# A change to a kernel

A Trainium2 kernel in Tile. Each change is traced through the code before it is run; then its result is given, and at the end why.

## The inputs

From the reference program:

~~~python
D_MODEL = 1024
BATCH = 1
SEQ = 1024
DEPTH = 1
DEC_BATCH = 1
DEC_SEQ = 64
PAST_LEN = 128
CHUNK = 64
PLE_DIM = 256
N_HEADS = 8
QK_NOPE = 64
QK_ROPE = 32
QK_DIM = QK_NOPE + QK_ROPE
V_DIM = 64
Q_LORA = 256
KV_LORA = 256
ROPE_THETA = 10000.0
ATTN_SCALE = QK_DIM ** -0.5
CONV_DIM = 512
CONV_W = 3
N_GROUPS = 4
EXPERTS_PER_GROUP = 8
N_EXPERTS = N_GROUPS * EXPERTS_PER_GROUP
TOP_K = 2
EXPERT_HIDDEN = 256
MOE_BLOCK = 128
Q_BLOCK = 128
EPS = 1e-6
IN_COLS = Q_LORA + KV_LORA + QK_ROPE + 3 * CONV_DIM + 2 * D_MODEL
kernel_name = "mla_shortconv_gated_hier_moe_stream_step"
_drawn_inputs = setup_inputs
def setup_inputs(seed: int = 0) -> dict:
    key = jax.random.key(seed)
    ks = jax.random.split(key, 32)
    L = DEPTH
    return {
        "x_prompt": _normal(ks[0], (BATCH, SEQ, D_MODEL), 1.0),
        "x_sample": _normal(ks[1], (DEC_BATCH, DEC_SEQ, D_MODEL), 1.0),
        "cache_kv_latent": _normal(ks[2], (L, DEC_BATCH, PAST_LEN, KV_LORA), 1.0),
        "cache_k_rope": _normal(ks[3], (L, DEC_BATCH, PAST_LEN, QK_ROPE), 1.0),
        "state_conv": _normal(ks[4], (L, DEC_BATCH, CONV_W - 1, CONV_DIM), 1.0),
        "p_prompt": _normal(ks[5], (L, BATCH, SEQ, PLE_DIM), 1.0),
        "p_sample": _normal(ks[6], (L, DEC_BATCH, DEC_SEQ, PLE_DIM), 1.0),
        "g_mix": _gain(ks[7], (L, D_MODEL)),
        "w_in": _normal(ks[8], (L, D_MODEL, IN_COLS), D_MODEL ** -0.5),
        "g_cq": _gain(ks[9], (L, Q_LORA)),
        "w_uq": _normal(ks[10], (L, Q_LORA, N_HEADS * QK_DIM), Q_LORA ** -0.5),
        "g_qn": _gain(ks[11], (L, QK_NOPE)),
        "g_qr": _gain(ks[12], (L, QK_ROPE)),
        "g_ckv": _gain(ks[13], (L, KV_LORA)),
        "w_ukv": _normal(ks[14], (L, KV_LORA, N_HEADS * (QK_NOPE + V_DIM)), KV_LORA ** -0.5),
        "g_kn": _gain(ks[15], (L, QK_NOPE)),
        "g_kr": _gain(ks[16], (L, QK_ROPE)),
        "w_oa": _normal(ks[17], (L, N_HEADS * V_DIM, D_MODEL), (N_HEADS * V_DIM) ** -0.5),
        "conv_w": _normal(ks[18], (L, CONV_W, CONV_DIM), CONV_W ** -0.5),
        "w_oc": _normal(ks[19], (L, CONV_DIM, D_MODEL), CONV_DIM ** -0.5),
        "w_o": _normal(ks[20], (L, D_MODEL, D_MODEL), D_MODEL ** -0.5),
        "g_ffn": _gain(ks[21], (L, D_MODEL)),
        "w_rg": _normal(ks[22], (L, D_MODEL, N_GROUPS), D_MODEL ** -0.5),
        "b_rg": _normal(ks[23], (L, N_GROUPS), 0.01),
        "w_re": _normal(ks[24], (L, D_MODEL, N_EXPERTS), D_MODEL ** -0.5),
        "b_re": _normal(ks[25], (L, N_EXPERTS), 0.01),
        "w1": _normal(ks[26], (L, N_EXPERTS, D_MODEL, EXPERT_HIDDEN), D_MODEL ** -0.5),
        "w3": _normal(ks[27], (L, N_EXPERTS, D_MODEL, EXPERT_HIDDEN), D_MODEL ** -0.5),
        "w2": _normal(ks[28], (L, N_EXPERTS, EXPERT_HIDDEN, D_MODEL), EXPERT_HIDDEN ** -0.5),
        "g_ple": _gain(ks[29], (L, D_MODEL)),
        "w_pg": _normal(ks[30], (L, D_MODEL, D_MODEL), D_MODEL ** -0.5),
        "w_ple": _normal(ks[31], (L, PLE_DIM, D_MODEL), PLE_DIM ** -0.5),
    }
def setup_inputs(seed=0):
    import zlib
    import numpy as np
    out = dict(_drawn_inputs(seed))
    spreads = {}
    factors = {'g_cq': 5.894,
     'g_qn': 7.779,
     'g_qr': 18.011,
     'g_kn': 5.203,
     'b_rg': 13.626,
     'g_ple': 7.122,
     'b_re': 3.454}
    for name, (base, spread) in spreads.items():
        noise = np.random.default_rng([zlib.crc32(name.encode()), seed]).standard_normal(out[name].shape)
        drawn = base * np.exp(spread * noise) if base else spread * noise
        out[name] = __import__('jax').numpy.asarray(drawn.astype(out[name].dtype))
    for name, factor in factors.items():
        out[name] = (out[name] * factor).astype(out[name].dtype)
    return out
~~~

## The kernel

This version passes the check below. Parts that the changes do not touch are left out, as marked.

~~~python
from contextlib import ExitStack
import concourse.bass as bass
import concourse.tile as tile
from concourse import mybir
from concourse._compat import with_exitstack
F32 = mybir.dt.float32
F32R = mybir.dt.float32r
BF16 = mybir.dt.bfloat16
I32 = mybir.dt.int32
AF = mybir.ActivationFunctionType
OP = mybir.AluOpType
AX = mybir.AxisListType
# ... lines 13 to 17 left out
D = 1024
KD = 8
# ... lines 20 to 26 left out
TN = [128] * 8 + [64]
NE = 32
CAP = 96
# ... lines 30 to 33 left out
def body(ctx, tc, a):
    nc = tc.nc
    def pool(name, bufs=1, side=None, space=None):
# ... lines 37 to 61 left out
    def split(p, raw, shape, tag, bufs, eng=None):
# ... lines 63 to 67 left out
    def rstd(out, ss, scale, n):
        nc.gpsimd.tensor_scalar(out=out, in0=ss, scalar1=scale, scalar2=EPS, op0=OP.mult, op1=OP.add)
        nc.gpsimd.tensor_tensor(out=out, in0=out, in1=mhalf[:out.shape[0], :n], op=OP.pow)
    def rstd_c(out, ss, cvec, n):
        nc.gpsimd.tensor_tensor(out=out, in0=ss, in1=cvec, op=OP.mult)
        nc.gpsimd.tensor_scalar(out=out, in0=out, scalar1=1.0, scalar2=EPS, op0=OP.mult, op1=OP.add)
# ... lines 74 to 85 left out
    x1d = dram.tile([T, D], F32, name="x1d")
    h2d = dram.tile([T, D], F32, name="h2d")
    Yd = dram.tile([A2, D], F32, name="Yd")
# ... lines 89 to 108 left out
    def g_split(g):
        wsp[g] = split(wp, wraw.pop(g), [128, KD, 128], "w", 2)
# ... lines 111 to 128 left out
    def ev_x(ct):
# ... lines 130 to 134 left out
        def f(ps, o, n):
# ... lines 136 to 138 left out
            if o + n == T:
# ... lines 140 to 144 left out
                for k in (1, 2):
                    nc.vector.scalar_tensor_tensor(out=cv, in0=u[:, k:k + UW - 2], scalar=cw[:, ct, k:k + 1], in1=cv,
                                                   op0=OP.mult, op1=OP.add)
# ... lines 148 to 159 left out
    grow = xp.tile([1, D], F32, name="grow")
# ... lines 161 to 163 left out
    xt_, hx_, rs_ = {}, {}, {}
    def A0(i):
        xt_[i] = xp.tile([128, D], F32, name="xt", bufs=3)[:TN[i]]
        nc.sync.dma_start(xt_[i], a["x"][128 * i:128 * i + TN[i]])
    def A1(i):
        junk = xp.tile([128, D], F32, name="junk")[:TN[i]]
        ss = xp.tile([128, 1], F32, name="ss", bufs=3)[:TN[i]]
        nc.scalar.activation(junk, xt_[i], AF.Square, accum_out=ss)
        rs_[i] = xp.tile([128, 1], F32, name="rs", bufs=3)[:TN[i]]
        rstd(rs_[i], ss, 1.0 / D, 1)
    hb_ = {}
    def B(i):
        hx = xp.tile([128, D], F32, name="hx", bufs=2)[:TN[i]]
        for b in range(2):
            c = slice(512 * b, 512 * b + 512)
            nc.vector.scalar_tensor_tensor(out=hx[:, c], in0=xt_[i][:, c], scalar=rs_[i], in1=gbk[b][:TN[i]],
                                           op0=OP.mult, op1=OP.mult)
        xt_.pop(i)
        hx_[i] = hx
    def Tr(i):
        hb_[i] = []
        for b in range(2):
            ps = bank()
            for j in range(4):
                k = 4 * b + j
                n = TN[i]
                nc.tensor.transpose(ps[:, 128 * j:128 * j + n], hx_[i][:, 128 * k:128 * k + 128], ident[:n, :n])
            hb_[i].append(ps)
        hx_.pop(i)
    def C(i):
        c0, n = 128 * i, TN[i]
# ... lines 195 to 232 left out
    xs_.close()
# ... lines 234 to 246 left out
    def open_gate():
        cs_.close()
# ... lines 249 to 263 left out
    def ev_y(d):
        gm = gm_t.pop(d)
# ... lines 266 to 289 left out
    def job_split(j):
# ... lines 291 to 293 left out
        if kind == "y":
            wsp["y", d] = split(gs_["p"], wraw.pop(("y", d)), [128, 4, 128], "woc", 1)
# ... lines 296 to 300 left out
    for j, (kind, d, g) in enumerate(jobs):
# ... lines 302 to 305 left out
        w = wsp.pop(("y", d) if kind == "y" else g)
# ... lines 307 to 330 left out
    gs_["s"].close()
    ws.close()
    zs.close()
# ... lines 334 to 363 left out
    def L_mm(i):
        p1, p2 = bank(), bank()
        for p, c in ((p1, slice(0, 256)), (p2, slice(256, 544))):
# ... lines 367 to 375 left out
    def fold(ps, tmp):
        nc.scalar.copy(tmp[0:64], ps[64:128])
        nc.vector.tensor_tensor(out=ps[0:64], in0=ps[0:64], in1=tmp[0:64], op=OP.add)
    def L_stat(i):
        p1, p2 = st3[i]
        ss = lp.tile([128, 3], F32, name="ss3", bufs=2)
# ... lines 382 to 386 left out
        nc.scalar.activation(cq, p1[:, 0:256], AF.Square, accum_out=ss[:, 0:1])
        nc.scalar.activation(ltk[:, 0:256], p2[:, 0:256], AF.Square, accum_out=ss[:, 1:2])
        nc.scalar.activation(ltk[:, 256:288], p2[:, 256:288], AF.Square, accum_out=ss[:, 2:3])
        rs = lp.tile([128, 3], F32, name="rs3", bufs=2)
        rstd_c(rs, ss, cnorm[:, 16:19], 3)
        st3[i] += [rs, cq, ltk]
    def L_norm(i):
        p1, p2, rs, cq, ltk = st3[i]
        c0, n = 128 * i, TN[i]
# ... lines 396 to 403 left out
        nc.vector.tensor_tensor(out=ltk[:, 272:288], in0=tk[:, 1, 0:16], in1=tk[:, 0, 16:32], op=OP.add)
# ... lines 405 to 414 left out
    def L_ev(i):
        ps, ps2 = st3.pop(i)
        c0, n = 128 * i, TN[i]
# ... lines 418 to 434 left out
    def q_a(i):
        xh, xl = cqT.pop(i)
        qn = hwp.tile([128, NH, 96], F32, name="qn")
        ss = hwp.tile([128, 16], F32, name="ssq")
        ps2 = [bank(), bank()]
        for b in range(2):
# ... lines 441 to 448 left out
            nc.scalar.activation(qn[:, 4 * b:4 * b + 4].rearrange("p h c -> p (h c)"), ps2[b][:, :384], AF.Square)
        nc.vector.tensor_reduce(out=ss[:, 0:8], in_=qn[:, :, 0:64], axis=AX.X, op=OP.add)
        nc.vector.tensor_reduce(out=ss[:, 8:16], in_=qn[:, :, 64:96], axis=AX.X, op=OP.add)
        rs = hwp.tile([128, 16], F32, name="rsq")
        rstd_c(rs, ss, cnorm[:, 0:16], 16)
        st4["q", i] = (ps2, rs, qn)
    def q_b(i):
        ps2, rs, qn = st4.pop(("q", i))
# ... lines 457 to 468 left out
        nc.vector.tensor_tensor(out=qn[:, :, 80:96], in0=tt[:, 1, :, 0:16], in1=tt[:, 0, :, 16:32], op=OP.add)
        nc.sync.dma_start(qnd[i // 4][:, :, i % 4].rearrange("q p c -> p q c"), qn.rearrange("p (q t) c -> p q (t c)", t=2))
    def kv_a(i):
        xh, xl = latT.pop(i)
# ... lines 473 to 484 left out
        nc.scalar.activation(kn.rearrange("p h c -> p (h c)"), p2[0], AF.Square)
        ss = hwp.tile([128, 8], F32, name="ssk")
        nc.vector.tensor_reduce(out=ss, in_=kn, axis=AX.X, op=OP.add)
        rs = hwp.tile([128, 8], F32, name="rsk")
        rstd(rs, ss, 1.0 / 64, 8)
# ... lines 490 to 497 left out
    def kv_b(i):
        p, rs, kn = st4.pop(("k", i))
# ... lines 500 to 521 left out
    def fg_ev(j, c):
# ... lines 523 to 525 left out
        nc.scalar.activation(g, fps.pop(j)[:, 0:n], AF.Tanh, scale=0.5)
        if j % 2:
            nc.vector.scalar_tensor_tensor(out=g, in0=g, scalar=1.0, in1=fw.pop(("y", j))[:, :n], op0=OP.add,
                                           op1=OP.mult)
        else:
            nc.vector.tensor_scalar(out=g, in0=g, scalar1=0.5, scalar2=0.5, op0=OP.mult, op1=OP.add)
# ... lines 532 to 538 left out
    def fill_n(n):
        for _ in range(n):
            if fill:
                fill.pop(0)()
# ... lines 543 to 561 left out
    for i in range(NT + 3):
# ... lines 563 to 565 left out
        if i == NT - 1:
            gs_["q"].close()
            hs.close()
# ... lines 569 to 598 left out
    psA.close()
    hws.close()
    us.close()
    lat.close()
# ... lines 603 to 645 left out
    def u_S(u):
# ... lines 647 to 652 left out
        q = slice(r0, r0 + 128)
        for c in range(nch):
            kk = slice(c0 + c * w, c0 + c * w + w)
# ... lines 656 to 663 left out
    def u_exp(u):
# ... lines 665 to 667 left out
        nc.scalar.activation(P[:, :nk].rearrange("p (c w) -> p c w", c=nch), s, AF.Exp, bias=nm, accum_out=sm)
# ... lines 669 to 675 left out
    def u_T(u):
        h, i = UN[u]
        P, nk, _ = un.pop(u)
# ... lines 679 to 703 left out
    def u_PV(u):
# ... lines 705 to 707 left out
        X = px.pop(u)
# ... lines 709 to 715 left out
        else:
            for t in range(i + 1):
                for j in range(2):
                    c = slice(128, 256) if t == i else slice(0, 256)
# ... lines 720 to 723 left out
    def u_out(h, po, c0, n):
        j, par = divmod(h, 2)
        g = slice(64 * par, 64 * par + 64)
        o = slice(64 - 64 * par, 128 - 64 * par)
        tmp = pp.tile([128, 256], F32, name="otmp", bufs=1)
        nc.scalar.copy(tmp[g, :n], po[o, :n])
        nc.vector.tensor_tensor(out=aT[j][g, c0:c0 + n], in0=tmp[g, :n], in1=po[g, :n], op=OP.add)
# ... lines 731 to 738 left out
    for u in range(-3, NU + 1):
        if 0 <= u < NU:
            u_T(u)
        if u + 3 < NU:
            h3, i3 = UN[u + 3]
            first = u == -3 or UN[u + 2][0] != h3
            if first:
                while todo:
                    todo.pop(0)()
# ... lines 748 to 757 left out
        if todo and u >= 0:
            todo.pop(0)()
# ... lines 760 to 765 left out
    pps.close()
    fill_n(999)
    qks.close()
    fgs.close()
    hbs.close()
    psS.close()
# ... lines 772 to 792 left out
    def e_load(e, js=range(6)):
        for j in js:
            r = slot(3 * EP[e % len(EP)][j // 3] + j % 3, [128, 1024], F32, "eraw")
            w_dma(r, a["we"][e, :, 1024 * j:1024 * j + 1024])
            eraw[e, j] = r
# ... lines 798 to 807 left out
    def y_split(d):
        st6["w", d] = split(yp, st6.pop(("r", d)), [128, 4, 128], "woa", 2)
    def y_ev(d, c, ps, o, n):
        mc, ga = st6["g", d, 0], st6["g", d, 1]
        g = ga[:, o:o + n]
        nc.vector.tensor_tensor(out=g, in0=g, in1=ps[:, :n], op=OP.mult)
        nc.gpsimd.tensor_tensor(out=g, in0=g, in1=mc[:, o:o + n], op=OP.add)
        for i in range(3 * c, 3 * c + 3):
            v = g[:, 128 * i - o:128 * i - o + TN[i]]
            h = mT[i][0][:, d, 0:TN[i]]
            hi(h, v)
            lo(mT[i][1][:, d] if i < 8 else mT[i][0][:, d, 64:], v, h)
    y_load(0)
    y_split(0)
    for o, n in MCH:
        for j in range(4):
            hi(aTh[j][:, o:o + n], aT[j][:, o:o + n])
            lo(aTl[j][:, o:o + n], aT[j][:, o:o + n], aTh[j][:, o:o + n])
    ats.close()
    lgp = ctx.enter_context(pool("lgp", side="right"))
    lg = lgp.tile([128, NT, 36], F32, name="lg")
    brt = lgp.tile([128, 36], F32, name="brt")
    gates = lgp.tile([128, 2, NT], F32, name="gates")
    gm = lgp.tile([128, NT], F32, name="gm")
    m1 = lgp.tile([128, NT, 4], F32, name="m1")
    m2 = lgp.tile([128, NT, 4], F32, name="m2")
    goh = lgp.tile([128, NT, 4], F32, name="goh")
    idx = lgp.tile([128, 2, NE], I32, name="idx")
    ovi = lgp.tile([1, 24], I32, name="ovi")
    c1 = lgp.tile([128, 164], F32, name="c1")
    c2 = lgp.tile([128, 5, NT], F32, name="c2")
    gplc = lgp.tile([128, KD], F32, name="gplc")
    M = lgp.tile([128, 2, NT, 32], BF16, name="M")
    rnk = lgp.tile([128, 2, NT], F32, name="rnk")
    slr = lgp.tile([128, 2, NT], F32, name="slr")
    mcf = lgp.tile([128, 32], BF16, name="mcf")
    trib = lgp.tile([128, 128], BF16, name="trib")
    oneb = lgp.tile([128, 128], BF16, name="oneb")
    nc.vector.memset(oneb, 1.0)
    nc.vector.memset(lg[:, NT - 1], 0.0)
    was, wap = opened("woA", side="right")
    wo = {}
    wos = {k: slot(q, [128, 2, 512], F32R, "wos") for k, q in ((0, 18), (1, 19), (2, 20), (3, 21), (4, 22), (5, 23), (7, 17))}
    def wo_get(k):
        wo[k] = []
        for b in range(2):
            v = load(wap, [128, 512], a["wo"][:, k, 512 * b:512 * b + 512], "wo", 2)
            if b == 0 and k in wos:
                h, l = wos[k][:, 0], wos[k][:, 1]
                hi(h, v)
                lo(l, v, h)
                wo[k].append((h, l))
            else:
                wo[k].append(split(wap, v, [128, 512], f"wo{k}{b}", 1))
    y_load(1)
    pend = None
    for d in range(8):
        w = st6.pop(("w", d))
        for ci, (o, n) in enumerate(MCH):
            ps = bank()
            for k in range(4):
                mm3(ps[:, :n], w[0][:, k], w[1][:, k], aTh[k][:, o:o + n], aTl[k][:, o:o + n], k == 0, k == 3)
            if pend:
                y_ev(*pend)
            pend = (d, ci, ps, o, n)
            if ci == 0 and d + 1 < 8:
                y_split(d + 1)
                if d + 2 < 8:
                    y_load(d + 2)
            if ci == 1 and d < 7:
                wo_get(d)
            if ci == 2 and d == 6:
                wo_get(7)
            if ci == 2 and d == 4:
                nc.sync.dma_start(brt, a["gsm"][:, 576:612].to_broadcast([128, 36]))
                nc.sync.dma_start(c1, a["rc"].to_broadcast([128, 164]))
                nc.sync.dma_start(c2, a["rt"])
                nc.sync.dma_start(gplc, a["gpleT"])
    y_ev(*pend)
    ys.close()
    fx2s = ExitStack()
    fx2.append(fx2s.enter_context(pool("flex2")))
# ... lines 890 to 896 stand in the diff
    o_load(0)
    o_load(1)
    wr = xp2.tile([128, KD, 36], F32, name="wrt")
    gcf = xp2.tile([128, KD], F32, name="gcf")
    nc.sync.dma_start(gffn, a["gbig"][1:2, :].to_broadcast([128, D]))
    nc.sync.dma_start(wr, a["wr"])
    nc.sync.dma_start(gcf, a["gffnT"])
    nc.vector.tensor_tensor(out=wr, in0=wr, in1=gcf[:, :, None].to_broadcast([128, KD, 36]), op=OP.mult)
    wrs = xp2.tile([128, KD, 2, 36], F32R, name="wrs")
    nc.vector.tensor_copy(wrs[:, :, 0], wr)
    lo(wrs[:, :, 1], wr, wrs[:, :, 0])
    id2 = xp2.tile([72, 36], F32, name="id2")
    nc.vector.tensor_tensor(out=id2, in0=ident[0:72, 0:36], in1=ident[0:72, 36:72], op=OP.add)
    tri = xp2.tile([128, 128], F32, name="tri")
    nc.sync.dma_start(tri, a["tri"])
    nc.vector.tensor_copy(trib, tri)
    pso = {}
    def o_mm(i, b, fill):
        ps = pso[i, b] = bank()
        for k in range(KD):
            wh, wl = wo[k][b]
            if i < 8:
                mm3(ps, mT[i][0][:, k], mT[i][1][:, k], wh, wl, k == 0, k == KD - 1)
            else:
                mm2(ps, mT[i][0][:, k], wh, wl, k == 0, k == KD - 1)
            for f, *args in fill.get(k, ()):
                f(*args)
    def o_add(i, b):
        ps = pso.pop((i, b))
        x1 = x1_[i]
        c = slice(512 * b, 512 * b + 512)
        n = TN[i]
        for o in range(0, 128, n):
            nc.vector.tensor_tensor(out=x1[:n, c], in0=x1[:n, c], in1=ps[o:o + n], op=OP.add)
    def o_sq(i):
        h2 = xp2.tile([128, D], F32, name="h2", bufs=1)
        ss = xp2.tile([128, 1], F32, name="ss4", bufs=2)
        n = TN[i]
        nc.scalar.activation(h2[:n], x1_[i][:n], AF.Square, accum_out=ss[:n])
# ... lines 936 to 941 stand in the diff
        nc.vector.scalar_tensor_tensor(out=h2[:n], in0=x1[:n], scalar=rs_[i][:n], in1=gffn[:n], op0=OP.mult,
                                       op1=OP.mult)
        nc.sync.dma_start(h2d[r0:r0 + n], h2[:n])
        nc.sync.dma_start(x1d[r0:r0 + n], x1[:n])
    def o_tr(i, b):
        if b == 0:
            hb6[i] = [xp2.tile([128, KD, 128], F32R, name=f"h2T{x}", bufs=1) for x in "hl"]
        ps, n = bank(), TN[i]
        for j in range(4):
            k = 4 * b + j
            nc.tensor.transpose(ps[:, 128 * j:128 * j + n], x1_[i][:n, 128 * k:128 * k + 128], ident[:n, :n])
        h, l = (x[:, 4 * b:4 * b + 4, 0:n] for x in hb6[i])
        v = ps.rearrange("p (j n) -> p j n", j=4)[:, :, 0:n]
        hi(h, v)
        lo(l, v, h)
    def o_rt(i, k0, k1):
        if k0 == 0:
            prt[i] = bank()
        ps, n = prt[i], TN[i]
        for k in range(k0, k1):
            nc.tensor.matmul(ps[0:72, 0:n], wrs[:, k].rearrange("p s n -> p (s n)"), hb6[i][0][:, k, 0:n],
                             start=k == 0, stop=False, skip_group_check=True)
            nc.tensor.matmul(ps[0:36, 0:n], wrs[:, k, 0], hb6[i][1][:, k, 0:n], start=False, stop=k == KD - 1,
                             skip_group_check=True)
        if k1 == KD:
            lgT = xp2.tile([72, 128], F32, name="lgT")
            nc.scalar.copy(lgT[:, 0:n], prt.pop(i)[0:72, 0:n])
            prt[i] = lgT
    def o_lg(i):
        ps, n = bank(), TN[i]
        nc.tensor.matmul(ps[:n, 0:36], prt.pop(i)[:, 0:n], id2, start=True, stop=True)
        nc.vector.scalar_tensor_tensor(out=lg[:n, i], in0=ps[:n, 0:36], scalar=rs_.pop(i)[:n], in1=brt[:n],
                                       op0=OP.mult, op1=OP.add)
    V_ = nc.vector
    gdesc, edesc, rid, ovn = c1[:, 0:4], c1[:, 4:12], c1[:, 12:140], c1[:, 140:140 + NOV]
    val, tok4 = c2[:, 0], c2[:, 1:5].rearrange("p (k s) t -> p k s t", k=2)
    MCs, mss, prk = {0: None}, {}, {}
    ORD = [0, 1, 2, 3, 4, 5, 8, 6, 7]
    def small(name, *sh, dt=F32, bufs=2):
        return xp2.tile([128] + list(sh), dt, name=name, bufs=bufs)
# ... lines 982 to 993 stand in the diff
        V_.scalar_tensor_tensor(out=wg, in0=gl, scalar=gm[:, i:i + 1], in1=gdesc, op0=OP.is_ge, op1=OP.mult)
        V_.tensor_tensor(out=d1, in0=d1, in1=ed, op=OP.mult)
        V_.tensor_reduce(out=wm, in_=wg, axis=AX.X, op=OP.max)
        V_.tensor_reduce(out=wm1, in_=d1, axis=AX.X, op=OP.max)
        V_.tensor_scalar(out=goh[:, i], in0=gdesc, scalar1=wm, scalar2=val[:, i:i + 1], op0=OP.is_equal, op1=OP.mult)
# ... lines 999 to 1004 stand in the diff
        V_.tensor_reduce(out=wm2, in_=d2, axis=AX.X, op=OP.max)
        V_.tensor_tensor(out=oh2, in0=ed, in1=g4(wm2), op=OP.is_equal)
        V_.tensor_tensor(out=M[:, 1, i].rearrange("p (g e) -> p g e", g=4), in0=oh2, in1=g4(goh[:, i]), op=OP.mult)
        ms = small("ms", 32, dt=BF16)
        V_.tensor_tensor(out=ms, in0=M[:, 0, i], in1=M[:, 1, i], op=OP.add)
        mss[i] = ms
        r = ORD.index(i)
        mc = mcf if r == NT - 1 else small("mc", 32, dt=BF16, bufs=3)
        br = small("br", 2, 2, 32, dt=F32R, bufs=1)
        V_.tensor_tensor(out=br, in0=M[:, :, i, None, :].to_broadcast([128, 2, 2, 32]),
                         in1=tok4[:, :, :, i, None].to_broadcast([128, 2, 2, 32]), op=OP.mult)
        prk[i] = br
        if i == 0:
            V_.tensor_copy(mc, ms)
# ... lines 1019 to 1024 stand in the diff
            nc.tensor.matmul(ps[:, 0:32], oneb, MCs[ORD.index(i)], start=True, stop=False)
        nc.tensor.matmul(ps[:, 0:32], trib, mss[i], start=i == 0, stop=True)
        pr = small("pr", 2, 32)
        V_.tensor_tensor(out=pr, in0=M[:, :, i], in1=ps[:, None, 0:32].to_broadcast([128, 2, 32]), op=OP.mult)
        V_.tensor_reduce(out=rnk[:, :, i], in_=pr, axis=AX.X, op=OP.add)
        am = small("am", 2, CAP, dt=F32R, bufs=1)
        for k in range(2):
            V_.tensor_scalar(out=am[:, k], in0=rid[:, 0:CAP], scalar1=rnk[:, k, i:i + 1], scalar2=None,
                             op0=OP.is_equal)
        prk[i] = (am, prk[i])
    def route3(i):
        am, br = prk.pop(i)
        for k in range(2):
            nc.tensor.matmul(tab[:CAP], am[:, k], br[:, k].rearrange("p s e -> p (s e)"), start=(i == 0 and k == 0),
                             stop=(i == ORD[-1] and k == 1), skip_group_check=True)
    ET = mybir.EngineType
    order = ExitStack()
    order.enter_context(tc.manual_schedule(engines={ET.PE, ET.DVE, ET.Activation, ET.Pool, ET.SP}))
    for i in range(6):
        p = i - 1
        o_mm(i, 0, {} if i == 0 else {
            **({0: [(route3, i - 2)]} if i >= 2 else {}), 1: [(o_tr, p, 1), (o_h2, p)], 4: [(o_rt, p, 0, 4)],
            5: [(o_rt, p, 4, 8)], 7: [(o_lg, p), (route1, p)]})
        o_add(i, 0)
        if 1 <= i:
            o_load(i + 1)
        if i == 5:
            o_load(7)
        if i == 0:
            e_load(2, range(3))
        if i == 1:
            e_load(2, range(3, 6))
        if i >= 1:
            e_load((i - 1) // 3, ((i - 1) % 3, 3 + (i - 1) % 3))
        o_mm(i, 1, {**({5: [(route2, p)]} if i >= 1 else {}), 6: [(o_tr, i, 0)]})
        o_add(i, 1)
        o_sq(i)
    o_mm(6, 0, {0: [(route3, 4)], 1: [(o_tr, 5, 1), (o_h2, 5)], 4: [(o_rt, 5, 0, 4)], 5: [(o_rt, 5, 4, 8)],
                7: [(o_lg, 5), (route1, 5)]})
    o_add(6, 0)
    o_load(8)
    e_load(1, (2, 5))
    o_mm(7, 0, {5: [(route2, 5)]})
    o_add(7, 0)
    o_mm(8, 0, {0: [(route3, 5)]})
    o_add(8, 0)
    e_load(3)
    o_mm(8, 1, {6: [(o_tr, 8, 0)]})
# ... lines 1073 to 1086 stand in the diff
    wpx = {}
    def wpx_get(q):
        if q not in wpx:
            wpx[q] = slot(9 + q, [128, 1024], F32R, "wpx")
        return wpx[q]
    def e_hi(e, j):
        if e == NE and j >= NHL:
            q = 2 * (j - NHL)
            h, l = wpx_get(q), wpx_get(q + 1)
        else:
            h = whp.tile([128, 1024], F32R, name="weh", bufs=NHL)
            l = whp.tile([128, 1024], F32R, name="wel", bufs=NHL)
        raw = eraw[e, j]
        if e == NE:
            nc.scalar.activation(h, raw, AF.Copy, scale=gplc[:, j:j + 1])
        else:
            hi(h, raw)
        wsl[e, j] = (h, l, raw)
    def e_lo(e, j, eng=None):
        h, l, raw = wsl[e, j]
        if e == NE:
            nc.vector.scalar_tensor_tensor(out=l, in0=raw, scalar=gplc[:, j:j + 1], in1=h.bitcast(F32), op0=OP.mult,
                                           op1=OP.subtract)
        else:
            lo(l, raw, h, eng)
        wsl[e, j] = (h, l)
    def e_split(e, j):
# ... lines 1114 to 1131 stand in the diff
    xs2.close()
    xgs_, xgp = opened("xg")
    xT, ab, act, aT2, yy = {}, {}, {}, {}, {}
    xgs = [xgp.tile([128, D], F32, name=f"xg{j}", bufs=1) for j in range(3)]
    def gather(buf, col):
        nc.gpsimd.indirect_dma_start(out=buf, out_offset=None, in_=h2d[:, :],
                                     in_offset=bass.IndirectOffsetOnAxis(ap=col, axis=0),
                                     bounds_check=T - 1, oob_is_err=False)
    def x_tr(e, buf, b, p, n):
        xTh = p.tile([128, 4, n], F32R, name=f"xTh{b}", bufs=1)
        xTl = p.tile([128, 4, n], F32R, name=f"xTl{b}", bufs=1)
        ps = bank()
        for j in range(4):
            k = 4 * b + j
            nc.tensor.transpose(ps[:, 128 * j:128 * j + n], buf[:n, 128 * k:128 * k + 128], ident[:n, :n])
        v = ps.rearrange("p (j n) -> p j n", j=4)[:, :, 0:n]
        hi(xTh[:, :, 0:n], v)
        lo(xTl[:, :, 0:n], v, xTh[:, :, 0:n])
        xT[e, b] = (xTh, xTl)
    def w13_mm(e, k0, k1, n):
        if k0 == 0:
            ab[e] = bank()
        for k in range(k0, k1):
            h, l = xT[e, k // 4]
            wh, wl_ = wsl[e, k // 2]
            c = slice(512 * (k % 2), 512 * (k % 2) + 512)
            mm3(ab[e][:n], h[:, k % 4, 0:n], l[:, k % 4, 0:n], wh[:, c], wl_[:, c], k == 0, k == KD - 1)
    def act_(e, p, n):
        sa = p.tile([128, 256], F32, name="sa", bufs=1)
        ps = ab.pop(e)
        nc.scalar.activation(sa[:n], ps[:n, 0:256], AF.Silu)
        nc.vector.tensor_tensor(out=sa[:n], in0=sa[:n], in1=ps[:n, 256:512], op=OP.mult)
        act[e] = sa
    def a_tr(e, p, n):
        ps = bank()
        sa = act.pop(e)
        for j in range(2):
            nc.tensor.transpose(ps[:, 128 * j:128 * j + n], sa[:n, 128 * j:128 * j + 128], ident[:n, :n])
        ath = p.tile([128, 2, n], F32R, name="ath", bufs=1)
        atl = p.tile([128, 2, n], F32R, name="atl", bufs=1)
        v = ps[:, 0:256].rearrange("p (j n) -> p j n", j=2)[:, :, 0:n]
        hi(ath[:, :, 0:n], v)
        lo(atl[:, :, 0:n], v, ath[:, :, 0:n])
        aT2[e] = (ath, atl)
    def w2_mm(e, b, p, n):
        if b == 0:
            yy[e] = p.tile([128, D], F32, name="y", bufs=NY)
        h, l = aT2[e]
        c = slice(512 * b, 512 * b + 512)
        ps = bank()
        for k in range(2):
            wh, wl_ = wsl[e, 4 + k]
            mm3(ps[:n], h[:, k, 0:n], l[:, k, 0:n], wh[:, c], wl_[:, c], k == 0, k == 1)
        nc.scalar.copy(yy[e][:n, c], ps[:n])
    def scatter(buf, col):
        nc.gpsimd.indirect_dma_start(out=Yd[:, :], out_offset=bass.IndirectOffsetOnAxis(ap=col, axis=0), in_=buf,
# ... lines 1188 to 1201 stand in the diff
        for d in sh:
            n *= d
        n = n // 2 if dt == BF16 else n
        v = scr[:, pos[0]:pos[0] + n]
        pos[0] += n
        v = v if dt == F32 else v.bitcast(dt)
        return v if len(sh) == 1 else v.rearrange("p (a b) -> p a b", b=sh[1])
    def gate_values():
        gd = small2(NT, 4)
        V_.tensor_tensor(out=gd, in0=lg[:, :, 0:4], in1=gm[:, :, None].to_broadcast([128, NT, 4]), op=OP.subtract)
        nc.scalar.activation(gd, gd, AF.Exp)
        gs = small2(NT)
        V_.tensor_reduce(out=gs, in_=gd, axis=AX.X, op=OP.add)
        p2 = small2(NT)
        V_.tensor_tensor(out=m2, in0=m2, in1=m1, op=OP.subtract)
        V_.tensor_tensor(out=m2, in0=m2, in1=goh, op=OP.mult)
        V_.tensor_reduce(out=p2, in_=m2, axis=AX.X, op=OP.add)
        nc.scalar.activation(p2, p2, AF.Exp)
        V_.scalar_tensor_tensor(out=gs, in0=p2, scalar=1.0, in1=gs, op0=OP.add, op1=OP.mult)
        V_.reciprocal(gates[:, 0], gs)
        V_.tensor_tensor(out=gates[:, 1], in0=gates[:, 0], in1=p2, op=OP.mult)
    def overflow_counts():
        ps = bank()
        nc.tensor.matmul(ps[:, 0:32], oneb, MCs[NT], start=True, stop=True)
        cnt = small2(32)
        V_.tensor_scalar(out=cnt, in0=ps[:, 0:32], scalar1=float(127 - CAP), scalar2=None, op0=OP.add)
        ci = small2(32, dt=I32)
        V_.tensor_copy(ci, cnt)
        V_.tensor_scalar(out=ci, in0=ci, scalar1=7, scalar2=None, op0=OP.arith_shift_right)
        ov = small2(32)
        V_.tensor_copy(ov, ci)
        V_.memset(cnt, 1.0)
        inc = small2(32)
        V_.tensor_tensor_scan(out=inc, data0=cnt, data1=ov, initial=0.0, op0=OP.mult, op1=OP.add)
        exc = small2(32)
        V_.tensor_tensor(out=exc, in0=inc, in1=ov, op=OP.subtract)
        ove = small2(NOV, 32, dt=BF16)
        V_.tensor_tensor(out=ove[0:1], in0=inc[0:1, None, :].to_broadcast([1, NOV, 32]),
                         in1=ovn[0:1, :, None].to_broadcast([1, NOV, 32]), op=OP.is_le)
        ovf = small2(24)
        V_.memset(ovf[0:1], 0.0)
        V_.tensor_reduce(out=ovf[0:1, 1:NOV + 1], in_=ove[0:1], axis=AX.X, op=OP.add)
        V_.tensor_scalar(out=ovf[0:1], in0=ovf[0:1], scalar1=31.0, scalar2=None, op0=OP.min)
        V_.tensor_copy(ovf[0:1, 0:1], inc[0:1, 31:32])
        V_.tensor_copy(ovi, ovf[0:1])
        pr = ove[:, 0:2 * NT]
        V_.tensor_tensor(out=pr, in0=M.rearrange("p k t e -> p (k t) e"),
                         in1=exc[:, None, :].to_broadcast([128, 2 * NT, 32]), op=OP.mult)
        V_.tensor_reduce(out=slr.rearrange("p k t -> p (k t)"), in_=pr, axis=AX.X, op=OP.add)
        V_.scalar_tensor_tensor(out=slr, in0=slr, scalar=128.0, in1=rnk, op0=OP.mult, op1=OP.add)
        V_.tensor_scalar(out=slr, in0=slr, scalar1=float(1 - CAP), scalar2=None, op0=OP.add)
# ... lines 1253 to 1258 stand in the diff
    XS = ((2, 5, 8), (20, None, None), (0, 1, 6), (7, 3, 4), (21, 22, 23), (18, 19, None), (2, 5, 8), (20, None, None),
          (0, 1, 6))
    def pl_load(j):
        for k in range(2):
            PL["r", j, k] = slot((24, 27)[j] + k, [128, 1024], F32, "plr")
            w_dma(PL["r", j, k], a[("pT", "wple")[j]][:, k, 0:1024])
        if j == 0:
            PL["r8"] = slot(26, [128, 2, 64], F32, "plr8")
            w_dma(PL["r8"], a["pT"][:, :, NP:])
    def pl_split(j, k):
        h = PL["h", j, k] = slot((21, 3)[j] + k, [128, 1024], F32R, "plh")
        l = PL["l", j, k] = slot((0, 6)[j] + k, [128, 1024], F32R, "pll")
        r = PL["r", j, k]
        hi(h, r)
        lo(l, r, h[:])
        if j == k == 0:
            t = PL["c8"] = slot(23, [128, 2, 128], F32R, "plc8")
            hi(t[:, :, 0:64], PL["r8"])
            lo(t[:, :, 64:128], PL["r8"], t[:, :, 0:64])
    def ple(i):
        t = plo[i] = slot((24, 27, 15)[i // 3] + i % 3, [128, D], F32, "plo")
        r0 = 128 * i
        for b in range(2):
            ps = bank()
            c = slice(512 * b, 512 * b + 512)
            for k in range(2):
                wh, wl_ = PL["h", 1, k][:, c], PL["l", 1, k][:, c]
                if i < 8:
                    mm3(ps, PL["h", 0, k][:, r0:r0 + 128], PL["l", 0, k][:, r0:r0 + 128], wh, wl_, k == 0, k == 1)
                else:
                    mm2(ps, PL["c8"][:, k], wh, wl_, k == 0, k == 1)
            if i < 8:
                nc.scalar.copy(t[:, c], ps)
            else:
                nc.scalar.copy(t[0:64, c], ps[64:128])
                nc.vector.tensor_tensor(out=t[0:64, c], in0=t[0:64, c], in1=ps[0:64], op=OP.add)
    def wpg_load(s):
        for k in range(3 * s, min(3 * s + 3, KD)):
            eraw[NE, k] = slot(12 + k, [128, 1024], F32, "eraw")
            w_dma(eraw[NE, k], a["wpg"][:, k])
    def late(e):
        if e + 6 < NE:
            e_load(e + 6)
        elif e == NE - 6:
            pl_load(0), pl_load(1)
        elif e == NE - 5:
            wpg_load(0), wpg_load(1)
    order = ExitStack()
    order.enter_context(tc.manual_schedule(engines={ET.Pool, ET.SP}))
    for e in range(NE):
        nx = e + 1
        sp = [(nx, j) for j in range(6)] if nx < NE else []
        if nx == NE:
            sp = [("p", 0, 0), ("p", 0, 1), ("p", 1, 0), ("p", 1, 1)] + [(NE, j) for j in range(4)]
        def some(n):
            for _ in range(n):
                if sp:
                    x = sp.pop(0)
                    pl_split(*x[1:]) if x[0] == "p" else e_split(*x)
        if e + 3 < NE:
            gather(xgs[e % 3][:CAP], idx[:CAP, 0, e + 3:e + 4])
        some(1)
        w13_mm(e, 0, 2, CAP)
        if e >= 1:
            a_tr(e - 1, ep, CAP)
        w13_mm(e, 2, 4, CAP)
        if e >= 1:
            w2_mm(e - 1, 0, ep, CAP)
            w2_mm(e - 1, 1, ep, CAP)
            scatter(yy.pop(e - 1)[:CAP], idx[:CAP, 1, e - 1:e])
        some(2)
        if nx < NE:
            x_tr(nx, xgs[nx % 3], 0, ep, CAP)
        some(2)
        w13_mm(e, 4, 8, CAP)
        if nx < NE:
            x_tr(nx, xgs[nx % 3], 1, ep, CAP)
        act_(e, ep, CAP)
        some(9)
        late(e)
    a_tr(NE - 1, ep, CAP)
    for b in range(2):
        w2_mm(NE - 1, b, ep, CAP)
    scatter(yy.pop(NE - 1)[:CAP], idx[:CAP, 1, NE - 1:NE])
# ... lines 1343 to 1345 left out
    order.close()
    for i in range(1, 4):
        ple(i)
    eps_.close()
    xgs_.close()
    ops_, op_ = opened("ovf")
    order = ExitStack()
    order.enter_context(tc.manual_schedule(engines={ET.DVE, ET.Activation, ET.SP}))
# ... lines 1354 to 1358 left out
    with tc.For_i(0, nov, 1) as i:
        ev = nc.values_load(ovi[0:1, bass.ds(i + 1, 1)], engines=(mybir.EngineType.SP,), min_val=0, max_val=NE - 1,
                            skip_runtime_bounds_check_because="bounded by a minimum on the chip")
        xgo = op_.tile([128, D], F32, name="xgo", tag="xyo")
        nc.gpsimd.memset(xgo, 0.0)
        rb = op_.tile([128, 128], F32, name="rb")
        V_.tensor_scalar(out=rb, in0=rid, scalar1=bs, scalar2=None, op0=OP.add)
        V_.tensor_scalar(out=bs, in0=bs, scalar1=128.0, scalar2=None, op0=OP.add)
# ... lines 1367 to 1373 left out
        V_.tensor_scalar(out=gs, in0=ps[:, 0:2], scalar1=NOROW, scalar2=None, op0=OP.add)
        gather(xgo, gs[:, 0:1])
        for b in range(2):
            x_tr("o", xgo, b, op_, 128)
# ... lines 1378 to 1386 left out
        yo = op_.tile([128, D], F32, name="yo", tag="xyo")
# ... lines 1388 to 1398 left out
    ops_.close()
    XY = {}
    def f_x(i, p=None):
        XY[i] = [fp.tile([128, D], F32, name=f"xy{k}{i % 2}") if q is None else slot(q, [128, D], F32, "xy")
                 for k, q in enumerate(XS[i])]
        r0, n = 128 * i, TN[i]
# ... lines 1405 to 1409 left out
    def f_y(i):
        r0, n = 128 * i, TN[i]
        for k in range(2):
            nc.sync.dma_start(XY[i][1 + k][:n], Yd[T * k + r0:T * k + r0 + n])
    def f_comb(i):
        n = TN[i]
        x2, y0, y1 = (t[:n] for t in XY[i])
        for k in range(2):
            nc.vector.scalar_tensor_tensor(out=x2, in0=(y0, y1)[k], scalar=gates[:n, k, i:i + 1], in1=x2,
                                           op0=OP.mult, op1=OP.add)
        ss = fp.tile([128, 1], F32, name="ss5", bufs=2)[:n]
        nc.scalar.activation(y0, x2, AF.Square, accum_out=ss)
        rs = fp.tile([128, 1], F32, name="rs5", bufs=4)[:n]
        rstd(rs, ss, 1.0 / D, 1)
        F[i] = [rs]
    def f_tr(i):
        n = TN[i]
# ... lines 1427 to 1438 left out
    def f_mm(i, c0, n):
        rs, hh, hl = F[i]
        m = TN[i]
        x2 = XY[i][0][:m]
        c = slice(c0, c0 + n)
# ... lines 1444 to 1451 left out
        if m < 128:
            nc.scalar.copy(sg, ps[m:])
            nc.vector.tensor_tensor(out=sg, in0=sg, in1=ps[:m], op=OP.add)
        nc.scalar.activation(sg, ps if m == 128 else sg, AF.Sigmoid, scale=rs)
        nc.vector.tensor_tensor(out=sg, in0=sg, in1=plo[i][:m, c], op=OP.mult)
        nc.vector.tensor_tensor(out=x2[:, c], in0=sg, in1=x2[:, c], op=OP.add)
    def f_out(i, c=slice(0, D), eng=nc.gpsimd):
        r0, n = 128 * i, TN[i]
# ... lines 1460 to 1473 left out
    order.close()
# ... lines 1475 to 1488 left out
    f_out(NT - 1, slice(0, 512), nc.sync)
    for c in (512, 768):
        f_mm(NT - 1, c, 256)
        f_out(NT - 1, slice(c, c + 256), nc.sync)
    fs.close()
    fx2s.close()
    fxs.close()
    whs.close()
    pst.close()
    psB.close()
def pack(inp):
# ... lines 1500 to 1563 left out
    for i in range(NT):
        t = 128 * i + np.arange(128)
        v = np.arange(128) < TN[i]
# ... lines 1567 to 1574 left out
OUTS = {"o_y": (T, D), "o_lat": (T, 288), "o_conv": (128, 4, 4)}
def kernel(**inputs):
# ... lines 1577 to 1595 left out
    return (cp(y[:NP], 1, NP, D), cp(y[NP:], 1, NS, D),
            cp(lat[:NP, :256], 1, 1, NP, 256), cp(lat[:NP, 256:], 1, 1, NP, 32), cp(conv[0:2], 1, 1, 2, 512),
            cp(lat[NP:, :256], 1, 1, NS, 256), cp(lat[NP:, 256:], 1, 1, NS, 32), cp(conv[2:4], 1, 1, 2, 512))
~~~

## The check

Each version is built for the chip and then run in the instruction-level simulator with its race detector on. The run must end, and the outputs must be finite and agree with the reference within bounds. A version can fail by a data race, a semaphore race, a deadlock, NaN or inf, wrong values, a read of memory that it has not written, or a refusal by the build. The simulator fills memory that was never written with NaN and refuses most reads of bytes that still belong to an earlier tile. Tile gives a tile its slot at its first write; tiles of one tag take their slots in the order in which the code first writes them, while other ready work may be reordered; a deadlock over slots is found when the kernel is built.

## Change 1, to the kernel above

~~~diff
--- before.py
+++ after.py
@@ -890,7 +890,7 @@
     xs2, xp2 = opened("xw")
     wbs, wbp = opened("woB")
     gffn = xp2.tile([128, D], F32, name="gffn")
-    x1_, rs_, h2_, hb6, prt = {}, {}, {}, {}, {}
+    x1_, rs_, h2_, hb6, prt, sqh = {}, {}, {}, {}, {}, {}
     def o_load(i):
         x1_[i] = (wbp if i == 6 else xp2).tile([128, D], F32, name="x1", bufs=1 if i == 6 else 2)
         nc.sync.dma_start(x1_[i][:TN[i]], a["x"][128 * i:128 * i + TN[i]])
@@ -936,6 +936,18 @@
         rs_[i] = xp2.tile([128, 1], F32, name="rs4", bufs=2)
         rstd(rs_[i][:n], ss[:n], 1.0 / D, 1)
         h2_[i] = h2
+    def o_sq_half(i, b):
+        n = TN[i]
+        if b == 0:
+            h2_[i] = xp2.tile([128, D], F32, name="h2", bufs=1)
+            sqh[i] = xp2.tile([128, 2], F32, name="ss4h", bufs=1)
+        c = slice(512 * b, 512 * b + 512)
+        nc.scalar.activation(h2_[i][:n, c], x1_[i][:n, c], AF.Square, accum_out=sqh[i][:n, b:b + 1])
+        if b == 1:
+            ss = sqh.pop(i)
+            rs_[i] = xp2.tile([128, 1], F32, name="rs4", bufs=2)
+            nc.gpsimd.tensor_tensor(out=ss[:n, 0:1], in0=ss[:n, 0:1], in1=ss[:n, 1:2], op=OP.add)
+            rstd(rs_[i][:n], ss[:n, 0:1], 1.0 / D, 1)
     def o_h2(i):
         x1, h2 = x1_[i], h2_.pop(i)
         r0, n = 128 * i, TN[i]
@@ -982,12 +994,14 @@
     def g4(x):
         return x[:, :, None].to_broadcast([128, 4, 8])
     ed = edesc[:, None, :].to_broadcast([128, 4, 8])
-    def route1(i):
+    r1 = {}
+    def route1a(i):
         gl = lg[:, i, 0:4]
         el = lg[:, i, 4:36].rearrange("p (g e) -> p g e", g=4)
         d1, d2, oh1, oh2, es2 = (small(n, 4, 8, bufs=1) for n in ("d1", "d2", "oh1", "oh2", "es2"))
         wg, wm = small("wg", 4), small("wm", 1)
         wm1, wm2 = small("wm1", 4), small("wm2", 4)
+        r1[i] = d2, oh2, es2, wm2
         V_.tensor_reduce(out=m1[:, i], in_=el, axis=AX.X, op=OP.max)
         V_.tensor_reduce(out=gm[:, i:i + 1], in_=gl, axis=AX.X, op=OP.max)
         V_.tensor_tensor(out=d1, in0=el, in1=g4(m1[:, i]), op=OP.is_ge)
@@ -999,6 +1013,8 @@
         V_.tensor_tensor(out=oh1, in0=ed, in1=g4(wm1), op=OP.is_equal)
         V_.scalar_tensor_tensor(out=es2, in0=oh1, scalar=-1e30, in1=el, op0=OP.mult, op1=OP.add)
         V_.tensor_tensor(out=M[:, 0, i].rearrange("p (g e) -> p g e", g=4), in0=oh1, in1=g4(goh[:, i]), op=OP.mult)
+    def route1b(i):
+        d2, oh2, es2, wm2 = r1.pop(i)
         V_.tensor_reduce(out=m2[:, i], in_=es2, axis=AX.X, op=OP.max)
         V_.tensor_tensor(out=d2, in0=es2, in1=g4(m2[:, i]), op=OP.is_ge)
         V_.tensor_tensor(out=d2, in0=d2, in1=ed, op=OP.mult)
@@ -1019,6 +1035,9 @@
         else:
             V_.tensor_tensor(out=mc, in0=MCs[r], in1=ms, op=OP.add)
         MCs[r + 1] = mc
+    def route1(i):
+        route1a(i)
+        route1b(i)
     def route2(i):
         ps = bank()
         if i:
@@ -1073,14 +1092,17 @@
     o_add(8, 1)
     o_sq(8)
     o_mm(6, 1, {1: [(o_tr, 8, 1), (o_h2, 8)], 3: [(o_rt, 8, 0, 8)],
-                5: [(o_lg, 8), (route1, 8)], 6: [(o_tr, 6, 0)]})
+                4: [(o_lg, 8), (route1a, 8)], 6: [(o_tr, 6, 0)]})
     o_add(6, 1)
     o_sq(6)
+    route1b(8)
     e_load(4, (2, 5, 0, 3))
-    o_mm(7, 1, {1: [(o_tr, 6, 1), (o_h2, 6)], 2: [(route2, 8)], 3: [(o_rt, 6, 0, 8)], 4: [(route3, 8)],
-                5: [(o_lg, 6), (route1, 6)], 6: [(o_tr, 7, 0)]})
+    o_mm(7, 1, {0: [(o_tr, 6, 1)], 1: [(route2, 8), (o_h2, 6)], 2: [(o_rt, 6, 0, 8)], 3: [(route3, 8)],
+                4: [(o_lg, 6), (route1a, 6)], 5: [(o_sq_half, 7, 0)], 6: [(o_tr, 7, 0)]})
     o_add(7, 1)
-    o_sq(7)
+    route1b(6)
+    o_tr(7, 1)
+    o_sq_half(7, 1)
     wbs.close()
     was.close()
     whs, whp = opened("ewhl", side="right")
@@ -1114,18 +1136,14 @@
         e_hi(e, j)
         e_lo(e, j)
     e_load(4, (1, 4))
-    o_tr(7, 1)
-    o_h2(7)
-    e_hi(0, 0)
-    e_lo(0, 0, nc.gpsimd)
     o_rt(7, 0, 8)
     route2(6)
+    o_h2(7)
     o_lg(7)
     route3(6)
     route1(7)
-    for j in range(1, 6):
+    for j in range(6):
         e_hi(0, j)
-    e_lo(0, 1, nc.gpsimd)
     route2(7)
     route3(7)
     V_.tensor_scalar(out=idx[:CAP].rearrange("p s e -> p (s e)"), in0=tab[:CAP], scalar1=NOROW, scalar2=None, op0=OP.add)
@@ -1188,14 +1206,9 @@
                                      in_offset=None, bounds_check=A2 - 1, oob_is_err=False)
     for e in range(3):
         nc.gpsimd.memset(xgs[e], 0.0)
+    for e in range(3):
         gather(xgs[e][:CAP], idx[:CAP, 0, e:e + 1])
-    for j in range(2, 6):
-        e_lo(0, j)
-    e_load(5)
-    order.close()
     eps_, ep = opened("moe", bufs=2)
-    x_tr(0, xgs[0], 0, ep, CAP)
-    x_tr(0, xgs[0], 1, ep, CAP)
     scr, pos = ep.tile([128, D], F32, name="y", bufs=NY), [0]
     def small2(*sh, dt=F32):
         n = 1
@@ -1253,6 +1266,12 @@
         V_.scalar_tensor_tensor(out=slr, in0=rnk, scalar=float(CAP), in1=slr, op0=OP.is_ge, op1=OP.mult)
         V_.tensor_scalar(out=slr, in0=slr, scalar1=-1.0, scalar2=None, op0=OP.add)
     gate_values()
+    for j in range(6):
+        e_lo(0, j)
+    e_load(5)
+    order.close()
+    x_tr(0, xgs[0], 0, ep, CAP)
+    x_tr(0, xgs[0], 1, ep, CAP)
     overflow_counts()
     PL = {}
     plo = {}
~~~

### Trace

1. The diff, hunk by hunk.
- A dict `sqh` is added.
- `o_sq_half(i, b)` is new. It uses tag "h2" (bufs 1), tag "ss4h" [128,2] (bufs 1), tag "rs4" (bufs 2), ACT accumulation and one Pool add.
- `route1` is cut into `route1a` and `route1b`; `r1` carries d2, oh2, es2 and wm2.
- In `o_mm(6,1)`, `o_lg(8)` and `route1a(8)` move to k=4, and `route1b(8)` follows `o_sq(6)`.
- In `o_mm(7,1)` the hooks shift and `o_sq_half(7,0)` is at k=5. Then come `route1b(6)`, `o_tr(7,1)` and `o_sq_half(7,1)`.
- `o_h2(7)` goes after `route2(6)`, and all six `e_hi(0,j)` follow `route1(7)`.
- The three `xgs` memsets precede the three gathers.
- `gate_values()` and `e_lo(0,0..5)` now stand inside the manual schedule. `e_load(5)`, `order.close()` and `x_tr(0,..)` come after them.

2. Does `o_sq_half(7,0)` read finished data? It reads `x1_[7][:, 0:512]`. `o_add(7,0)` adds exactly that slice and is emitted before `o_mm(8,0)`. Half 1 reads 512:1024, after `o_add(7,1)`. Both halves have a completed producer that Tile tracks.

3. Are both sums written before they are read? b=0 writes `sqh[7][:n, 0:1]` and b=1 writes column 1. Both go through `accum_out`, whose result the Trainium skill (ScalarE activation tables) describes as the sum of the fp32 results along the free dim. Pool then adds column 1 into column 0, SBUF only and 128 rows, since TN[7]=128. `rstd` takes column 0 with scale 1/D, so the mean square equals the former one up to rounding. The operands are legal for Pool.

4. Slot of "h2" with bufs=1: h2(7) is now first written at k=5 of `o_mm(7,1)`. The previous tenant is h2(6). Its last accessor is the store `h2d[r0:r0+n]` in `o_h2(6)`, emitted at k=1. That store stands on SP behind `e_load(4, (2, 5, 0, 3))`. Suppose those loads wait for a slot that the `o_mm(7,1)` matmuls still read. ACT then stops at k=5. Can PE still reach k=7? After k=5, PE needs the matmuls of k=6 and k=7 and a bank for `o_tr(7,0)`. The lgT copy that `o_lg(6)` reads was issued on ACT before the half square. Banks taken in `o_mm(7,1)` are its own, `o_tr(6,1)`, `route2(8)`, `o_rt(6)`, `o_lg(6)` and `o_tr(7,0)`: six, as before the change. The middle four are evacuated by ACT or DVE work emitted before the k=5 square. PE is not behind ACT, so there is no cycle.

5. "rs4", bufs 2: rs(8) is popped by `o_lg(8)` at k=4, after `o_h2(8)` at k=1. rs(6) serves `o_h2(6)` at k=1 and `o_lg(6)` at k=4. rs(7) takes the slot of rs(8), whose readers have all been issued. `o_h2(7)` precedes `o_lg(7)`, which pops rs(7). No KeyError and no reversed wait.

6. Split routing. `route1b` uses `i`, `m2`, `es2`, `d2`, `ed`, `wm2`, `oh2`, `M`, `goh` and globals. d1, wg, wm, wm1 and oh1 are not used there. `M[:, 0, i]` and `goh[:, i]` are written in `route1a`. `es2` has bufs=1: es2(8) is last read in `route1b(8)`, emitted before `route1a(6)` writes es2(6). es2(6) is last read in `route1b(6)`, before `route1(7)`. d2 and oh2 are first written in part b or in the same order. No slot waits on a later DVE instruction.

7. "br", bufs=1: br(8) is written in `route1b(8)`; its predecessor br(5) is read by `route3(5)` in `o_mm(8,0)`. br(6) is written after `o_add(7,1)`, and `route3(8)` is at k=3 of that matmul group. br(7) is written in `route1(7)`, right after `route3(6)`. "am" follows: am(6) in `route2(6)` after `route3(8)`, am(7) in `route2(7)` after `route3(6)`. This would have been the place for a deadlock had `route1b(6)` stood before DVE work that `route3(8)` needs; it does not.

8. Rank prefixes: ORD is 0,1,2,3,4,5,8,6,7. `route1b(8)` has r=6, reads MCs[6] and writes MCs[7]. `route1b(6)` has r=7 and writes MCs[8]. `route1(7)` has r=8 and writes `mcf`. `route2(8)`, (6) and (7) read MCs[6], [7] and [8]. "ms" has two slots: ms(7) replaces ms(8), read by `route2(8)`. The `tab` accumulation order is still 8, 6, 7, start and stop unchanged.

9. Transposed tiles "h2Th/h2Tl", bufs=1: in `o_mm(6,1)`, `o_tr(8,1)` is at k=1, `o_rt(8)` at 3 and `o_tr(6,0)` at 6. In `o_mm(7,1)`, `o_tr(6,1)` is at 0, `o_rt(6)` at 2, `o_tr(7,0)` at 6. Each rewrite follows the last matmul read. `o_tr(7,1)` follows `o_add(7,1)`, then `o_rt(7,0,8)` reads all eight blocks. lgT is consumed by `o_lg` before the next `o_rt` in each case.

10. Does the later `o_h2(7)` starve the gathers? Its store to `h2d` is emitted before any `gather`, and Tile tracks the DRAM tile. Its own input x1_[7] is not rewritten. `h2_[7]` holds squares as junk until this full overwrite.

11. Weights of expert 0: `e_hi(0, 0..5)` sets (h, l, raw). `e_lo(0, j)` runs for all six, after `gate_values()` and before any `w13_mm(0, ...)`. The two former Pool calls now use the default engine on the same bytes. `e_load(5)` still follows every read of `eraw[0, j]`, so reuse of that raw slot waits only on earlier work. Before the change all six h tiles were also written before the last four l tiles, so the live count does not grow.

12. `gate_values` within the manual schedule: its inputs lg, gm, m1, m2 and goh are complete after `route1(7)`. `scr` is tag "y" in pool "moe", opened after `xs2.close()`. If it lies over old "xw" bytes, it waits for readers emitted earlier: the `o_h2(7)` stores, `o_rt(7)`, `route3(7)`. ACT needs only the DVE subtract for the first Exp and the DVE reduce for the second, alternating in emitted order. No wait points at `e_lo` or `x_tr`. `overflow_counts` reads MCs[9], which is `mcf` in pool "lgp", not closed.

13. xgs: three memsets, then three gathers into [:CAP] of the same tiles on Pool. Each gather follows its memset through the tile dependency, and `x_tr(0)` reads `xgs[0]` after its gather. The Trainium skill (DMA page) puts the ordering in the completion semaphore, which Tile emits. The x_tr tags xTh0 and xTh1 are new, written outside the schedule as before.

14. Space: "ss4h" adds 8 data bytes per partition, plus padding. The growth is small.

15. Weighing: no fault was found. The riskiest new access is the write of h2(7) at k=5, closed by `o_h2(6)` at k=1 and by a PE stream that needs nothing later from ACT. Next is br(6), closed by `(route3, 8)` at k=3. What remains is the small pool growth and unprinted slot maps. The forecast is a pass.

Verdict before the run: it passes the check (chance of passing: 86 in 100).

### Result

The version passed the check. It also gave the right result on a Trainium2 chip.

## Why change 1 passed

A near version deadlocked:

~~~text
DeadlockException: Deadlock detected!
Tile h2_9400 (needed by I-9402, InstActivation from kernel.py::945) is waiting for a slot of tag 'h2' (without tag= or offset=, a tile's tag is its name) of pool 'xw' (bufs=1); all of that tag's slots are held by h2_9374.
If the tiles on a line above must be live at the same time, raise bufs= for their tag or give some of them another tag.
  line 1609, in kernel: with tile.TileContext(nc, schedule_with_timeline_sim=True) as tc:
~~~

From that version to this one:

~~~diff
--- before.py
+++ after.py
@@ -1098,7 +1098,6 @@
     route1b(8)
     e_load(4, (2, 5, 0, 3))
-    o_sq_half(7, 0)
     o_mm(7, 1, {0: [(o_tr, 6, 1)], 1: [(route2, 8), (o_h2, 6)], 2: [(o_rt, 6, 0, 8)], 3: [(route3, 8)],
-                4: [(o_lg, 6), (route1a, 6)], 6: [(o_tr, 7, 0)]})
+                4: [(o_lg, 6), (route1a, 6)], 5: [(o_sq_half, 7, 0)], 6: [(o_tr, 7, 0)]})
     o_add(7, 1)
     route1b(6)
~~~

The easiest place to break is the single slot of tag `h2` (`bufs=1`) under the manual schedule, where ACT, DVE and SP keep the code's order. `o_sq(6)` writes h2(6). Its last uses are in `o_h2(6)`: the DVE overwrite and the store `nc.sync.dma_start(h2d[r0:r0+n], h2[:n])`. Here `(o_h2, 6)` is hooked at k=1 of `o_mm(7,1)` and `(o_sq_half, 7, 0)` at k=5, so ACT's write of h2(7) waits only for work placed before it.

The near version called `o_sq_half(7, 0)` before `o_mm(7, 1)`, ahead of `o_h2(6)`. Its message fits: the activation needing `h2_9400` waits for the slot of tag `h2` held by `h2_9374`. These are likely h2(7) and h2(6). The link that closes the cycle is likely this: `o_tr(6,1)` stands before `o_h2(6)`, and its `lo` on the in-order DVE needs the output of `hi`, which may be an ACT copy placed behind the blocked square. The engine of `hi` is left out and the message does not name it.

The deciding rule comes from the message and the code: with one slot, a new tile's first write must not stand, on an in-order engine, before work that the old tile's last use needs. The near version gave no program, so nothing of it reached a chip. This version passed there too.

The trace in hindsight. The forecast was right. Step 4 decided it: it names h2(6) as the previous tenant, puts its last use at k=1 and the new write at k=5, and follows PE past the waiting ACT. The near run confirms that this order matters. The recounts hold: six banks taken, ORD positions 6, 7 and 8 for tiles 8, 6 and 7, three tables `MCs[6]`, `MCs[7]` and `MCs[8]`, and 8 data bytes for "ss4h". Step 4 rests partly on left-out lines: the engines of `hi` and `lo`, the queue of `w_dma` and the number of banks. Step 14 formed no pool total. The build's pass settles both doubts, space and slot order, for this version.

To carry over. When part of a tile's work is moved earlier in a manual schedule and its tag has `bufs=1`, find the previous tile's last access, store included, and check that neither it nor anything it needs stands behind the new first write on an in-order engine.
